# A change to a kernel

A Trainium2 kernel in raw Bass. Each change is traced through the code before it is run; then its result is given, and at the end why.

## The inputs

From the reference program:

~~~python
D_MODEL = 1024
BATCH = 1
SEQ = 256
DEPTH = 2
GRID_W = 64
RMS_EPS = 1e-6
NA_HEADS = 8
NA_HEAD_DIM = 64
NA_WIDTH = NA_HEADS * NA_HEAD_DIM
NA_KR = 8
NA_KC = 16
NA_QC = 16
NA_KCB = 2 * NA_QC
NA_NCB = GRID_W // NA_QC
FN_GROUPS = 8
FN_GROUP_DIM = 64
FN_WIDTH = FN_GROUPS * FN_GROUP_DIM
EVEN_IN = 3 * NA_WIDTH + FN_WIDTH
EVEN_MIX = NA_WIDTH + FN_WIDTH
ML_HEADS = 8
ML_QK_DIM = 64
ML_V_DIM = 128
ML_QK_WIDTH = ML_HEADS * ML_QK_DIM
ML_WIDTH = ML_HEADS * ML_V_DIM
ML_CHUNK = 64
ODD_IN = 2 * ML_QK_WIDTH + 2 * ML_WIDTH + 4 * ML_HEADS
MOE_GROUPS = 4
MOE_EXPERTS_PER_GROUP = 8
MOE_EXPERTS = MOE_GROUPS * MOE_EXPERTS_PER_GROUP
MOE_TOP_K = 2
MOE_FF = 512
MOE_BLOCK = 256
N_EVEN = (DEPTH + 1) // 2
N_ODD = DEPTH // 2
kernel_name = 'hybrid_natten_fnet_mlstm_hmoe_encoder'
_drawn_inputs = setup_inputs
def setup_inputs(seed: int = 0) -> dict:
    key = jax.random.key(seed)
    ks = jax.random.split(key, 21)
    nrm = lambda k, shape, scale: scale * jax.random.normal(k, shape, jnp.float32)
    gate_base = jnp.asarray([0.0, 3.0, 0.0, 3.0], jnp.float32)[None, :, None]
    od_gate_bias = (gate_base + nrm(ks[9], (N_ODD, 4, ML_HEADS), 0.1)).reshape(N_ODD, 4 * ML_HEADS)
    return {
        'x': nrm(ks[0], (BATCH, SEQ, D_MODEL), 1.0),
        'ev_norm': 1.0 + nrm(ks[1], (N_EVEN, D_MODEL), 0.05),
        'ev_w_in': nrm(ks[2], (N_EVEN, D_MODEL, EVEN_IN), D_MODEL ** -0.5),
        'ev_q_gain': 1.0 + nrm(ks[3], (N_EVEN, NA_HEAD_DIM), 0.05),
        'ev_k_gain': 1.0 + nrm(ks[4], (N_EVEN, NA_HEAD_DIM), 0.05),
        'ev_rel_bias': nrm(ks[5], (N_EVEN, NA_HEADS, 2 * NA_KR - 1, 2 * NA_KC - 1), 0.1),
        'ev_w_out': nrm(ks[6], (N_EVEN, EVEN_MIX, D_MODEL), EVEN_MIX ** -0.5),
        'od_norm': 1.0 + nrm(ks[7], (N_ODD, D_MODEL), 0.05),
        'od_w_in': nrm(ks[8], (N_ODD, D_MODEL, ODD_IN), D_MODEL ** -0.5),
        'od_gate_bias': od_gate_bias,
        'od_h_gain': 1.0 + nrm(ks[10], (N_ODD, ML_WIDTH), 0.05),
        'od_w_out': nrm(ks[11], (N_ODD, ML_WIDTH, D_MODEL), ML_WIDTH ** -0.5),
        'moe_norm': 1.0 + nrm(ks[12], (DEPTH, D_MODEL), 0.05),
        'moe_w_rg': nrm(ks[13], (DEPTH, D_MODEL, MOE_GROUPS), D_MODEL ** -0.5),
        'moe_b_rg': nrm(ks[14], (DEPTH, MOE_GROUPS), 0.01),
        'moe_w_re': nrm(ks[15], (DEPTH, D_MODEL, MOE_EXPERTS), D_MODEL ** -0.5),
        'moe_b_re': nrm(ks[16], (DEPTH, MOE_EXPERTS), 0.01),
        'moe_w_gate': nrm(ks[17], (DEPTH, MOE_EXPERTS, D_MODEL, MOE_FF), D_MODEL ** -0.5),
        'moe_w_up': nrm(ks[18], (DEPTH, MOE_EXPERTS, D_MODEL, MOE_FF), D_MODEL ** -0.5),
        'moe_w_down': nrm(ks[19], (DEPTH, MOE_EXPERTS, MOE_FF, D_MODEL), MOE_FF ** -0.5),
    }
def setup_inputs(seed=0):
    import zlib
    import numpy as np
    out = dict(_drawn_inputs(seed))
    spreads = {}
    factors = {}
    for name, (base, spread) in spreads.items():
        noise = np.random.default_rng([zlib.crc32(name.encode()), seed]).standard_normal(out[name].shape)
        drawn = base * np.exp(spread * noise) if base else spread * noise
        out[name] = jnp.asarray(drawn.astype(out[name].dtype))
    for name, factor in factors.items():
        out[name] = (out[name] * factor).astype(out[name].dtype)
    return out
~~~

## The kernel

This version passes the check below. Parts that the changes do not touch are left out, as marked.

~~~python
from contextlib import ExitStack
import numpy as np
import concourse.bass as bass
from concourse import mybir
P = 128
F32 = mybir.dt.float32
I32 = mybir.dt.int32
ALU = mybir.AluOpType
ACT = mybir.ActivationFunctionType
AX = mybir.AxisListType.X
ENG = mybir.EngineType
D = 1024
T = 256
TT = T // P
DC = D // P
# ... lines 16 to 30 left out
QUAD = 4
QUADS = EXPERTS // QUAD
CAP = P // QUAD
MAX_ROUNDS = T // CAP
DN_ROWS = FF // P
COLS = D // QUAD
# ... lines 37 to 45 left out
C_IDENT = 0
C_TRI = C_IDENT + P
# ... lines 48 to 82 left out
    qc = GRID_W - 1 - p % GRID_W
    lo = np.clip(qc - NA_WIN // 2, 0, GRID_W - NA_WIN)
    kc = np.arange(GRID_W)
    ok = (kc[None, :] >= lo[:, None]) & (kc[None, :] < lo[:, None] + NA_WIN)
    l0[:, C0_MASK:C0_SIZE] = np.where(ok, 0.0, NEG)
    l1 = np.zeros((P, C1_SIZE), np.float32)
    s, tt = p[:, None], t[None, :]
    fw0 = np.where(tt >= s, 0.0, NEG)
    bw1 = np.where(tt <= s + P, 0.0, NEG)
    bw0 = np.where(tt[:, :P] <= s, 0.0, NEG)
    fw1 = np.where(tt[:, :P] >= s, 0.0, NEG)
    l1[:, C1_MASK:C1_SEL] = np.concatenate([fw0, bw1, bw0, fw1], axis=1)
    for h in range(HEADS):
        l1[h % 4 * 32 + h, C1_SEL + h * P:C1_SEL + (h + 1) * P] = 1.0
    return common, l0, l1
# ... lines 98 to 105 stand in the diff
    with ctx:
        def sb(name, width, dt=F32):
            return ctx.enter_context(nc.sbuf_tensor(name, [P, width], dt))
        def sem(name):
            return ctx.enter_context(nc.semaphore(name))
        mem = sb("mem", SLOTS * SLOT + AREA)
        x = sb("x", TT * D)
        g_rows = sb("g_rows", P)
        g_cols = sb("g_cols", G_ROWS)
        g_dealt = sb("g_dealt", 3 * DC)
        cst = sb("cst", C_COMMON)
        w_route = sb("w_route", 2 * DC * ROUTE + CR - ROUTE)
        b_route = sb("b_route", 2 * ROUTE)
        w_gates = sb("w_gates", DC * 32)
        b_gates = sb("b_gates", 32)
        small = sb("small", 96)
        extra_i = sb("items_i", 8, I32)
        psum = ctx.enter_context(nc.psum_tensor("psum", [P, 8, 512], F32))
# ... lines 124 to 133 left out
        x3 = x[:, :].rearrange("p (t d) -> p t d", t=TT)
        x_in = slot(6)[:, 0:TT * D].rearrange("p (t d) -> p t d", t=TT)
        def g_norm(n):
            return (g_cols[:, G_EV:G_EV + DC], g_dealt[:, 0:DC], g_dealt[:, 2 * DC:3 * DC], g_dealt[:, DC:2 * DC])[n]
        g_moe = (g_norm(1), g_norm(3))
        def xnT_of(n):
            at = area if n % 2 else slot(4) if n == 0 else slot(3)
            return at[:, 0:DC * T].rearrange("p (c t) -> p c t", c=DC)
        ident = cst[:, C_IDENT:C_TRI]
        tri = cst[:, C_TRI:C_ONES]
        ones = cst[:, C_ONES:C_SLOTID]
        slotid = cst[:, C_SLOTID:C_RANKW]
        rankw = cst[:, C_RANKW:C_THR]
        thr = cst[:, C_THR:C_COMMON]
        fold_r = small[:, 40:40 + ROUTE]
        def bank(b):
            return psum[:, b, :]
        def up_bank(e):
            return 7 if e == STATIC - 1 else 4
        def mbank(b):
            return psum[:, (b + 4) % 8, :]
        def xT_bank(n, p):
            return bank(p + 4 if n == 2 else p)
        n_a = 4 + 2
        n_c = 6 + 2
        ORDER_C = (0, 1, 4, 5, 2, 3)
        BANK_C = (4, 2, 4, 6, 4, 6)
        DENSE = {"A": (0, 1, 2, 3, 9, 10), "C": (8, 9, 10, 0, 1, 2, 7, 8)}
        RING = {"B": tuple(range(SLOTS)), "D": (4, 1, 0, 2, 3, 9, 6, 10, 5, 7, 8)}
        landed = [sem(f"landed_{n}") for n in range(SLOTS)]
        used = {ph: sem(f"used_{ph}") for ph in "ABD"}
        total, arrived = [0] * SLOTS, {}
        for ph, n_loads in (("A", n_a), ("B", PIECES), ("C", n_c), ("D", PIECES)):
            for j in range(n_loads):
                if ph in RING and j // 3 == LOOP_AT:
                    continue
                n = DENSE[ph][j] if ph in DENSE else RING[ph][j % SLOTS]
                total[n] += 32 if ph in RING and j == SLOTS else 16
                arrived[ph, j] = (landed[n], total[n])
        def dense_slot(ph, j):
            return slot(DENSE[ph][j])
# ... lines 175 to 184 left out
        s_load = {n: sem(f"loaded_{n}") for n in
                  ("x", "x_low", "ident", "cst", "lc0", "lc1", "bias", "qkgain", "gains", "gmoe", "route", "gates")}
# ... lines 187 to 199 left out
        s_xTp = sem("xnT_in_psum")
        s_xTv = sem("xnT_copied")
        s_xTa = sem("xnT_copied_act")
        dvc = sem("dve_chain")
        s_out = sem("out_stored")
# ... lines 205 to 242 left out
        both_layers = {n: sem(n) for n in
                       ("logits", "gsub", "gexp", "esub", "eexp", "rank", "count", "mask", "rounds", "sel", "gsel", "disp",
                        "xT_a", "xT_v", "silu", "hT", "gtp", "gtc", "y", "done", "final_a", "final_v")}
        ms = [{**moe_sems(l), **both_layers} for l in range(2)]
# ... lines 247 to 295 left out
        M = {**carve(area[:, 0:DC * T], [("xT", DC * P), ("GT", TT * P), ("y", COLS), ("sg", P), ("h", P),
# ... lines 297 to 332 left out
        xc_lo = [xnT_of(2)[:, 0:DC // 2, t * P:(t + 1) * P] for t in range(TT)]
        xc_hi = [xnT_of(2)[:, DC // 2:DC, t * P:(t + 1) * P] for t in range(TT)]
# ... lines 335 to 359 left out
        def acc(g):
            return bank(g).rearrange("p (t n) -> p t n", t=TT), x3[:, :, g * COLS:(g + 1) * COLS]
        def x_by_rows(g):
            q = COLS // DC
            return x3.rearrange("p t (c q) -> p t q c", c=DC)[:, :, g * q:(g + 1) * q, :]
        def acc_and_x(l, g):
            if l == 1:
                return acc(g)
# ... lines 368 to 370 left out
        def _(sp):
            sp.dma_start(ident, a["c_common"][:, C_IDENT:C_TRI]).then_inc(s_load["ident"], 16)
# ... lines 373 to 407 left out
            def last_and_more(ph, l):
                s = ms[l]
# ... lines 410 to 419 left out
            for n in range(PIECES):
# ... lines 421 to 433 left out
                elif n == 6:
                    sp.wait_ge(s_ssq, 2)
                    sp.wait_ge(s_xTp, 4)
# ... lines 437 to 456 left out
            for n in range(PIECES):
# ... lines 458 to 468 left out
                elif n == 4:
                    sp.wait_ge(s_st, HEADS // 2)
                elif n == 5:
                    sp.wait_ge(s_nu, HEADS // 2)
                elif n == 6:
                    sp.wait_ge(s_nu, HEADS)
                    sp.wait_ge(s_hb, 2 * HEADS)
                elif n == 7:
                    sp.wait_ge(s_nu, HEADS)
                elif n == 8:
                    sp.wait_ge(s_hn, 2 * HEADS)
                    sp.wait_ge(s_hTp, HEADS)
                elif n < 11:
                    sp.wait_ge(s_proj["C"], 3 if n == 9 else 4)
# ... lines 483 to 493 stand in the diff
                return row.rearrange("(o n) -> o n", o=1).broadcast_to([P, n])
            pool.wait_ge(s_load["x"], 16)
            pool.wait_ge(s_load["x_low"], 16)
            for t in range(TT):
                pool.tensor_copy(x3[:, t].rearrange("p (c q) -> p c q", c=DC),
                                 x_in[:, t].rearrange("p (q c) -> p c q", c=DC)).then_inc(s_xd, 1)
            pool.wait_ge(*arrived["A", 3])
            for r in range(2):
                for k in range(BIAS_ROWS):
                    base = (k + 5 - r) * REL_C + (REL_C // 2 - (GRID_W - 1))
                    src = bass.AP(tensor=a["ev_rel_bias"].tensor, offset=base,
                                  ap=[[1, GRID_W], [REL_SIZE, HEADS], [1, GRID_W]])
                    pool.dma_start(bias_a[GRID_W * r:GRID_W * (r + 1), k], src).then_inc(s_load["bias"], 16)
            pool.wait_ge(s_load["bias"], 16 * 2 * BIAS_ROWS)
# ... lines 508 to 550 left out
        def _(act):
# ... lines 552 to 557 left out
            def norm(n):
                for t in range(TT):
# ... lines 560 to 563 left out
                    nc.scalar.activation(SQ[n][:, t * D:(t + 1) * D], (x3 if n else x_in)[:, t], ACT.Square,
# ... lines 565 to 568 left out
            def norm_by_tiles(n):
                act.wait_ge(s_load["gmoe"], 32)
                for t in range(TT):
                    act.wait_ge(s_x, TT * n - 1 + t)
                    nc.scalar.activation(SQ[n][:, t * SQ_STEP:t * SQ_STEP + D], x3[:, t], ACT.Square,
                                         accum_out=small[:, 8 + t:9 + t]).then_inc(s_ssq, 1)
                    act.wait_ge(s_xTp, TURNS_BEFORE[n] + 4 * t + 4)
                    nc.scalar.copy(xnT_of(n)[:, 6:8, t * P:(t + 1) * P],
# ... lines 577 to 585 left out
            def moe(ph, l):
                s = ms[l]
# ... lines 588 to 597 left out
                def last_and_more():
                    act.wait_ge(s["rounds"], l + 1)
                    extra = act.value_load(extra_i[0:1, l:l + 1], min_val=0, max_val=EXPERTS * (MAX_ROUNDS - 1))
                    with act.Fori(0, extra + 1) as i:
# ... lines 602 to 605 left out
                        act.wait_ge(s["more_pe"], i * 4 + 3)
                        nc.scalar.activation(M["sg"], bank(4)[:, 0:P], ACT.Silu).then_inc(s["more_act"], 1)
                        nc.scalar.copy(M["GT"], bank(6)[:, 0:T]).then_inc(s["more_act"], 1)
                        act.wait_ge(s["more_pe"], i * 4 + 4)
                        nc.scalar.copy(M["y"], bank(5)[:, 0:COLS]).then_inc(s["more_act"], 1)
                for e in range(STATIC):
                    if e == LOOP_AT:
                        last_and_more()
                    if e in (0, LOOP_AT):
                        copy_chunks(e // QUAD)
                    act.wait_ge(used[ph], 3 * place(e) + (1 if e == STATIC - 1 else 2))
                    nc.scalar.activation(M["sg"], bank(4)[:, 0:P], ACT.Silu).then_inc(s["silu"], 1)
                    act.wait_ge(s["gtp"], STATIC * l + e + 1)
                    nc.scalar.copy(M["GT"], bank(6)[:, 0:T]).then_inc(s["gtc"], 1)
                    if e % QUAD == QUAD - 1 and e + 1 != LOOP_AT:
# ... lines 621 to 633 stand in the diff
                    act.dma_start(small[64 * half:64 * half + 64, k:k + 1],
                                  a[name].rearrange("o d -> d o")).then_inc(s_load["qkgain"], 16)
            for b in range(2):
                act.wait_ge(used["A"], b + 1)
                nc.scalar.activation(u_block(0, b), mbank(2 * b), ACT.Copy,
                                     scale=inv_rms(0)).then_inc(s_ua["A"], 1)
                if b == 0:
                    act.dma_start(A["lcst"], a["c_layer0"]).then_inc(s_load["lc0"], 16)
                if b == 1:
                    act.wait_ge(s_ua["A"], 2)
                    act.wait_ge(s_uv["A"], 2)
                    nc.scalar.activation(A["sq"].rearrange("p (t n) -> p t n", t=TT), qk_a,
                                         ACT.Square).then_inc(s_qsq, 1)
                    act.wait_ge(s_qms, 1)
                    nc.scalar.activation(A["st"][:, 0:32], A["st"][:, 0:32], ACT.Sqrt).then_inc(s_qrt, 1)
# ... lines 649 to 659 left out
            def copy_f1(c):
                act.wait_ge(s_f1, c + 1)
                nc.scalar.copy(AB[:, c, 0:2 * HALF], mbank(6 + c % 2)[:, 0:2 * HALF]).then_inc(s_f1c, 1)
            def copy_probsT(h):
# ... lines 664 to 666 left out
                nc.scalar.copy(PT_a(h).rearrange("p (g j) -> p g j", j=GRID_W)[:, :, ::-1],
# ... lines 668 to 717 left out
            def sigmoid(k, n):
                act.wait_ge(s_cd, 7 + n)
                part = og[:, :, k * 512:(k + 1) * 512]
                nc.scalar.activation(part, part, ACT.Sigmoid).then_inc(s_og, 1)
# ... lines 722 to 742 left out
            for h in range(HEADS):
                if h == 1:
                    sigmoid(1, 12)
                if h == 3:
                    copy_hT(0)
                forward(h)
                if h:
                    h_roots(h - 1)
                h_squares(h)
                if h == 3:
                    copy_hT(1)
                elif h > 3:
                    copy_hT(h - 2)
            h_roots(HEADS - 1)
# ... lines 757 to 767 stand in the diff
            chain = [0]
            def join(n):
                chain[0] += n
                dve.wait_ge(dvc, chain[0])
            def link(ins):
# ... lines 773 to 783 stand in the diff
                if n == 0:
                    for c in range(DC):
                        dve.wait_ge(s_xTp, c // 4 + 1)
                        V.tensor_scalar(xnT_of(0)[:, c, 0:P], bank(c // 4)[:, c % 4 * P:(c % 4 + 1) * P], g_norm(0)[:, c:c + 1],
                                        None, ALU.mult).then_inc(s_xTv, 1)
                    for k in range(2):
                        dve.wait_ge(s_xTp, TT + k + 1)
                        V.tensor_tensor(xnT_of(0)[:, 4 * k:4 * k + 4, P:T], bank(2 + k).rearrange("p (c t) -> p c t", c=4),
# ... lines 792 to 804 stand in the diff
            def inv_rms(t):
                return small[:, 14 + t:15 + t]
            def root(t):
                return small[:, 12 + t:13 + t]
            def inv_square(t):
                return small[:, 16 + t:17 + t]
            def add_out(ph, nb, t):
                q = 512 // DC
                dve.wait_ge(s_proj[ph], 2 * t + nb + 1)
                dst = x3[:, t].rearrange("p (c q) -> p c q", c=DC)[:, :, nb * q:(nb + 1) * q]
                V.tensor_tensor(dst, dst, bank(4 + 2 * nb + t).rearrange("p (q c) -> p c q", c=DC),
                                ALU.add).then_inc(dvc, 1)
                join(1)
                if nb:
                    dve.sem_inc(s_x, 1)
            def moe(ph, l):
                s = ms[l]
# ... lines 822 to 836 left out
                def copy_tile(t):
                    for p in range(3):
                        dve.wait_ge(s_xTp, TURNS_BEFORE[n] + 4 * t + p + 1)
                        V.tensor_copy(xnT_of(n)[:, 2 * p:2 * p + 2, t * P:(t + 1) * P],
                                      bank(p).rearrange("p (c t) -> p c t", c=2)[:, :, t * P:(t + 1) * P]).then_inc(s_xTv, 1)
# ... lines 842 to 908 left out
                def select(q):
                    for t in range(TT):
                        for k in range(QUAD):
# ... lines 912 to 914 left out
                            ins = V.tensor_scalar(Ss_m[:, t, k], slotid[:, 0:CAP], rk3[:, t, e:e + 1], inv_rms(t),
                                                  ALU.is_equal, ALU.mult)
                            if e in (QUAD * q + QUAD - 1, STATIC - 1):
                                ins.then_inc(s["sel"], 1)
# ... lines 919 to 945 left out
                def gated(src, silu, n, done, up):
# ... lines 947 to 949 left out
                    V.transpose(hT_m, h_m).then_inc(done, 1)
# ... lines 951 to 968 left out
                        dve.wait_ge(s["more_dve"], i * 8 + 7)
                        V.transpose(hT_m, h_m).then_inc(s["more_dve"], 1)
                    dve.wait_ge(s["more_done"], extra + 2)
                for e in range(STATIC):
                    q, k = divmod(e, QUAD)
                    if e == LOOP_AT:
                        last_and_more()
                        select(q)
                        select_gates(e)
                    if k == 0 and q:
                        copy_chunks(q)
                    gated(bank(up_bank(e))[:, P:2 * P], s["silu"], STATIC * l + e + 1, s["hT"], 3 * place(e) + 2)
                    if e + 1 < STATIC and e + 1 != LOOP_AT:
                        dve.wait_ge(s["gtp"], STATIC * l + e + 1)
# ... lines 983 to 995 stand in the diff
                        dve.wait_ge(s["final_a"], 2 * (part + 1))
                        dve.sem_inc(s_x, 1)
            V.memset(mixT_a[:, 0:2, :], 0.0).then_inc(s_warm, 1)
            dve.wait_ge(s_gr, 1)
            V.tensor_copy(g_cols[:, :], mbank(3)[:, 0:G_ROWS]).then_inc(s_gc, 1)
            dve.wait_ge(s_load["ident"], 16)
            V.tensor_tensor(fold_r, ident[:, 0:ROUTE], ident[:, CR:CR + ROUTE], ALU.add).then_inc(s_gc, 1)
            dve.wait_ge(s_gc, 1)
            norm(0)
            x1 = [xnT_of(0)[:, 0:DC // 2, t * P:(t + 1) * P] for t in range(TT)]
            x2 = [xnT_of(0)[:, DC // 2:DC, t * P:(t + 1) * P] for t in range(TT)]
            dve.wait_ge(s_xTv, DC + 2)
            V.tensor_tensor(XS[0], x1[1], x2[1], ALU.add).then_inc(s_xs, 1)
            V.tensor_tensor(XS[2], x1[0], x1[1], ALU.subtract).then_inc(s_xs, 1)
# ... lines 1010 to 1025 left out
            for b in range(3):
                if b == 2:
# ... lines 1028 to 1036 left out
                    def scaled_sum(to, b_, t, add, n, done):
                        dve.wait_ge(s_pp, n)
                        V.scalar_tensor_tensor(to, bank(b_), inv_rms(t), add, ALU.mult, ALU.add).then_inc(done, 1)
# ... lines 1040 to 1117 left out
            st = C["st"]
            def qk_sum(b, t, b_, add, n):
                dve.wait_ge(s_pp, 7 + n)
                V.scalar_tensor_tensor(qkT_c[:, 4 * b:4 * b + 4, t * P:(t + 1) * P], bank(b_).rearrange("p (c t) -> p c t", c=4),
                                       QK_SCALE[b], qkT_c[:, 4 * b:4 * b + 4, add * P:(add + 1) * P],
                                       ALU.mult, ALU.add).then_inc(s_cd, 1)
            def og_sum(t, k, b_, add, n):
                dve.wait_ge(s_pp, 14 + n)
                V.scalar_tensor_tensor(og[:, t, k * 512:(k + 1) * 512], bank(b_), inv_rms(t), add,
                                       ALU.mult, ALU.add).then_inc(s_cd, 1)
            def v_sum(t, k, b_, add, n):
                dve.wait_ge(s_pp, 14 + n)
                V.scalar_tensor_tensor(ve[:, t, 4 * k:4 * k + 4, 0:ML_DV], bank(b_).rearrange("p (h e) -> p h e", h=4),
                                       inv_square(t), ve[:, add[0], 4 * add[1]:4 * add[1] + 4, 0:ML_DV],
                                       ALU.mult, ALU.add).then_inc(s_cd, 1)
# ... lines 1133 to 1139 stand in the diff
            dve.wait_ge(s_cx, 2)
            V.tensor_tensor(XC[3], xc_hi[0], XC[1], ALU.subtract).then_inc(s_cx, 1)
            V.tensor_tensor(XC[2], xc_lo[0], xc_lo[1], ALU.subtract).then_inc(s_cx, 1)
            dve.wait_ge(*arrived["C", 1])
            V.tensor_tensor(TC3, w_k[:, hi], w_k[:, lo], ALU.subtract).then_inc(s_ts, 1)
            dve.wait_ge(s_ts, 5)
            dve.wait_ge(*arrived["C", 0])
            V.tensor_tensor(w_k[:, lo], TC3, w_q[:, lo], ALU.add).then_inc(s_ts, 1)
            dve.wait_ge(s_gp, 1)
            V.tensor_copy(C["parts"], mbank(7)[:, 0:T]).then_inc(s_gpc, 1)
            dve.wait_ge(s_r1, 4)
            qk_sum(0, 0, 1, 1, 2)
            dve.wait_ge(s_ts, 6)
            V.tensor_tensor(w_q[:, hi], w_q[:, hi], w_k[:, lo], ALU.subtract).then_inc(s_ts, 1)
            qk_sum(1, 1, 7, 0, 4)
# ... lines 1155 to 1297 left out
                if h in (1, 2):
                    weigh(2 * h + 2)
                    weigh(2 * h + 3)
            h_mean_squares(HEADS - 1)
            h_normed(HEADS - 1)
            moe("D", 1)
        @block.tensor
        def _(pe):
            def mm(out_, lhsT, rhs, start=True, stop=True):
                return nc.tensor.matmul(out_, lhsT, rhs, start=start, stop=stop)
            def two_chunks_T(to, p, src):
                for c in range(2):
                    for t in range(TT):
                        k = 2 * p + c
# ... lines 1312 to 1326 stand in the diff
                w = dense_slot(ph, j).rearrange("p (c n) -> p c n", c=DC)
                for t in range(TT):
                    for c in range(DC):
                        if t == 0 and chunk0 is not None:
                            pe.wait_ge(chunk_sem, chunk0 + c + 1)
                        if midway is not None and t == 0 and c == DC // 2:
                            midway()
                        last = mm(bank(b0 + t), lhs[:, c, t * P:(t + 1) * P], w[:, c, :], c == 0, c == DC - 1)
                last.then_inc(used[ph], 1)
            def first_x_T(t):
                pe.wait_ge(s_load["x_low" if t else "x"], 16)
                for c in range(DC):
                    ins = nc.tensor.transpose(bank(2 * t + c // 4)[:, c % 4 * P:(c % 4 + 1) * P],
                                              x_in[:, t, c * P:(c + 1) * P], ident)
                    if c % 4 == 3:
                        ins.then_inc(s_xTp, 1)
            def first_block(b0):
                w = dense_slot("A", 0).rearrange("p (c n) -> p c n", c=DC)
                first_x_T(0)
                for t in range(TT):
                    for c in range(DC):
                        if t == 0:
                            pe.wait_ge(s_xTv, c + 1)
                            if c % 2 == 0:
                                pe.wait_ge(*((s_first[c // 2], 16) if c < 6 else arrived["A", 0]))
                        elif c % 4 == 0:
                            pe.wait_ge(s_xTv, DC + c // 4 + 1)
                        last = mm(bank(b0 + t), xnT_of(0)[:, c, t * P:(t + 1) * P], w[:, c, :], c == 0, c == DC - 1)
# ... lines 1355 to 1357 left out
            def logit_parts(l, t):
# ... lines 1359 to 1361 left out
                for c in range(DC):
                    if c == 6:
                        pe.wait_ge(s_xTa, n - 1 + t + 1)
                    elif c % 2 == 0:
                        pe.wait_ge(s_xTv, COPIES_BEFORE[n] + 3 * t + c // 2 + 1)
                    o = c % 2 * CR
                    w = w_route[:, (l * DC + c) * ROUTE:(l * DC + c) * ROUTE + CR]
                    last = mm(bank(6)[o:o + CR, t * P:(t + 1) * P], w, xnT_of(1)[:, c, t * P:(t + 1) * P], c < 2, c >= DC - 2)
                last.then_inc(s_lp, 1)
            def fold_parts(l, t):
                pe.wait_ge(s_lpc, TT * l + t + 1)
                mm(bank(4 + t)[:, 0:ROUTE], parts_m, fold_r).then_inc(ms[l]["logits"], 1)
            mask_m = M["mask"].rearrange("p (t e) -> p t e", t=TT)
            rank, count = bank(4)[:, 288:352], bank(5)[:, 64:96]
            def first_rank(l):
                pe.wait_ge(s_load["cst"], 16)
                pe.wait_ge(ms[l]["mask"], TT * l + 1)
                mm(rank[:, 0:32], tri, mask_m[:, 0]).then_inc(ms[l]["rank"], 1)
            def moe(ph, l):
                s = ms[l]
                x_T_tile(2 * l + 1, 1)
# ... lines 1383 to 1385 left out
                q_g = COLS // DC
                x_runs = x3.rearrange("p t (c q) -> p t c q", c=DC)
                def x_to_sum(g):
                    return mm(bank(g).rearrange("p (t q c) -> p t c q", t=TT, c=DC), ident,
                              x_runs[:, :, :, g * q_g:(g + 1) * q_g])
                def half_to_sum(g, t):
                    return nc.tensor.matmul(bank(g)[:, t * COLS:(t + 1) * COLS].rearrange("p (q c) -> p c q", c=DC), ident,
                                            x_runs[:, t, :, g * q_g:(g + 1) * q_g], start=t == 0, stop=True, skip_group_check=True)
                def gather_first(t):
                    pe.wait_ge(s["sel"], TT * QUADS * l + t + 1)
                    for half in (1, 0):
                        for c in range(4):
                            last = nc.tensor.matmul(bank(6 + half)[:, c * P:(c + 1) * P],
                                                    x3[:, t, (4 * half + c) * P:(4 * half + c + 1) * P],
# ... lines 1400 to 1414 left out
                def gather(out_, c, rhs):
                    for t in range(TT):
                        last = mm(out_, x3[:, t, c * P:(c + 1) * P], rhs[t], t == 0, t == TT - 1)
# ... lines 1418 to 1440 left out
                def down(d_slot, landed_by_row=None):
                    for r in range(DN_ROWS):
                        if landed_by_row is not None and r in landed_by_row:
                            pe.wait_ge(*landed_by_row[r])
                        for g in range(QUAD):
                            last = mm(bank(5)[g * CAP:(g + 1) * CAP, 0:COLS], hT_m[:, r, :],
                                      d_slot[:, r * D + g * COLS:r * D + (g + 1) * COLS], r == 0, r == DN_ROWS - 1)
                    return last
                def gates_T():
                    for t in range(TT):
                        last = nc.tensor.transpose(bank(6)[:, t * P:(t + 1) * P],
                                                   M["Gs"][:, t * P:(t + 1) * P], ident)
                    return last
                def combine(half_done=None):
                    for t in range(TT):
                        for g in range(QUAD):
                            last = nc.tensor.matmul(bank(g)[:, t * COLS:(t + 1) * COLS], M["GT"][g * CAP:(g + 1) * CAP, t * P:(t + 1) * P],
                                                    M["y"][g * CAP:(g + 1) * CAP, :], start=False, stop=True,
                                                    skip_group_check=True)
                        if t == 0 and half_done is not None:
                            last.then_inc(half_done, 1)
                    return last
                def gather_quad(q):
                    pe.wait_ge(s["sel"], TT * (QUADS * l + q + 1))
                    for half in (1, 0):
                        if half == 0:
                            pe.wait_ge(s["gtc"], STATIC * l + QUAD * q)
                        for c in range(4 * half, 4 * half + 4):
                            last = gather(bank(6 + half)[:, c % 4 * P:(c % 4 + 1) * P], c,
                                          [M["Ss"][:, t * P:(t + 1) * P] for t in range(TT)])
                        last.then_inc(s["disp"], 1)
                def last_and_more():
# ... lines 1473 to 1475 left out
                    with pe.Fori(0, extra + 1) as i:
# ... lines 1477 to 1487 left out
                        combine(s["more_slots"]).then_inc(s["more_done"], 1)
                for e in range(STATIC):
# ... lines 1490 to 1493 left out
                    if e == LOOP_AT:
                        pe.wait_ge(s["y"], STATIC * l + e)
                        pe.wait_ge(s["gtc"], STATIC * l + e)
                        combine().then_inc(s["more_done"], 1)
# ... lines 1498 to 1511 left out
                    if e not in (0, LOOP_AT):
                        pe.wait_ge(s["y"], STATIC * l + e)
                        pe.wait_ge(s["gtc"], STATIC * l + e)
                        combine()
                    pe.wait_ge(s["gsel"], TT * (STATIC * l + e + 1))
                    gates_T().then_inc(s["gtp"], 1)
                    if e in APART:
                        pe.wait_ge(*arrived[ph, n + 1])
                        one_half(1, piece_slot(ph, n + 1), k, b_=up_bank(e)).then_inc(used[ph], 1)
                    if k == QUAD - 1 and e + 1 != LOOP_AT:
                        gather_quad(q + 1)
                    pe.wait_ge(s["hT"], STATIC * l + e + 1)
                    if e == STATIC - 1:
                        down(piece_slot(ph, n + 2), {0: (s_hd, 16 * (l + 1)), 2: (s_h3, 16 * (l + 1)),
                                                     3: arrived[ph, n + 2]}).then_inc(used[ph], 1)
                    else:
                        pe.wait_ge(*arrived[ph, n + 2])
# ... lines 1529 to 1535 stand in the diff
            pe.wait_ge(s_load["ident"], 16)
            pe.wait_ge(s_load["gains"], 32)
            nc.tensor.transpose(mbank(3)[:, 0:G_ROWS], g_rows[0:G_ROWS, :], ident[0:G_ROWS, 0:G_ROWS]).then_inc(s_gr, 1)
            first_block(4)
            dense_block("A", 1, xnT_of(0), 6)
            pe.wait_ge(s_gc, 1)
            pe.wait_ge(s_xTv, DC + 2)
            x_lo = [xnT_of(0)[:, 0:DC // 2, t * P:(t + 1) * P] for t in range(TT)]
            x_hi = [xnT_of(0)[:, DC // 2:DC, t * P:(t + 1) * P] for t in range(TT)]
            def product(b_, xs, ws, first, chunks=range(DC // 2)):
                w = ws.rearrange("p (c n) -> p c n", c=DC // 2)
                for c in chunks:
                    last = nc.tensor.matmul(bank(b_), xs[:, c, :], w[:, c, :], start=first and c == 0, stop=True,
                                            skip_group_check=True)
# ... lines 1550 to 1612 left out
            def probs_T(h):
# ... lines 1614 to 1616 left out
                for kt in range(TT):
                    for qt in range(TT):
                        last = nc.tensor.transpose(mbank(4 + h % 2)[:, kt * T + qt * P:kt * T + (qt + 1) * P],
                                                   P_a[:, h % 4, qt, kt * P:(kt + 1) * P], ident)
# ... lines 1621 to 1658 left out
            probs_T(7)
            pe.wait_ge(s_o, HP - 1)
            out_rows(0, 0, range(HP - 1))
            out_rows(1, 0, range(HP - 1))
            times_v(HP - 1)
            out_rows(0, 1, range(HP - 2))
            pe.wait_ge(s_o, HP)
            out_rows(0, 0, (HP - 1,)).then_inc(s_proj["A"], 1)
            out_rows(1, 0, (HP - 1,)).then_inc(s_proj["A"], 1)
            out_rows(0, 1, (HP - 2,))
            x_T_tile(1, 0)
            out_rows(0, 1, (HP - 1,)).then_inc(s_proj["A"], 1)
            logit_parts(0, 0)
            out_rows(1, 1, (0,))
            fold_parts(0, 0)
# ... lines 1674 to 1680 stand in the diff
                w = ws.rearrange("p (c n) -> p c n", c=DC // 2)
                for c in chunks:
                    for k in range(4):
                        last = nc.tensor.matmul(bank(b_)[:, k * P:(k + 1) * P], w[:, c, k * P:(k + 1) * P], xs[:, c, :],
                                                start=first and c == 0 and k == 0, stop=True, skip_group_check=True)
                return last
            pe.wait_ge(*arrived["C", 0])
            for half, w_half, x_half in ((0, w_q[:, lo], xc_lo[0]), (1, w_q[:, hi], xc_hi[0])):
# ... lines 1689 to 1695 stand in the diff
            last.then_inc(s_gp, 1)
            def add_gate_parts():
                pe.wait_ge(s_gpc, 1)
                for t in range(TT):
                    last = mm(mbank(6)[:, t * 32:(t + 1) * 32], C["parts"][:, t * P:(t + 1) * P], C["fold"])
                last.then_inc(s_gt, 1)
            pe.wait_ge(*arrived["C", 1])
            pe.wait_ge(s_cx, 4)
            turned(6, w_k[:, hi], XC[3], True).then_inc(s_pp, 1)
            add_gate_parts()
            pe.wait_ge(s_ts, 5)
            turned(7, TC3, XC[2], True).then_inc(s_pp, 1)
            pe.wait_ge(s_ts, 6)
            turned(5, w_k[:, lo], XC[1], True).then_inc(s_pp, 1)
            pe.wait_ge(s_ts, 7)
# ... lines 1711 to 1716 left out
            for j in range(4):
                for t in range(TT):
                    last = nc.tensor.transpose(mbank(6 + j // 2)[:, (j % 2) * T + t * P:(j % 2) * T + (t + 1) * P],
                                               C["g4"][:, (t * 4 + j) * P:(t * 4 + j + 1) * P], ident)
# ... lines 1721 to 1748 left out
            for k, src in enumerate((a_c, E_c)):
                for d in range(2):
                    for t in range(TT):
                        o = ((k * 2 + d) * TT + t) * 8
                        last = nc.tensor.transpose(mbank(6)[:, o:o + 8], src[0:8, d, t * P:(t + 1) * P], ident[0:8, 0:8])
# ... lines 1754 to 1795 left out
            def head_T(h):
# ... lines 1797 to 1801 left out
                for t in range(TT):
                    last = nc.tensor.transpose(bank(2 + h % 2)[:, t * P:(t + 1) * P],
                                               h_c[:, t, h * ML_DV:(h + 1) * ML_DV], ident)
                last.then_inc(s_hTp, 1)
            def project(h, t, blocks=range(2)):
                if h == 0 and t == 0:
                    pe.wait_ge(*arrived["C", 6])
                    pe.wait_ge(*arrived["C", 7])
                    pe.wait_ge(s_ws, 2 * HEADS)
                pe.wait_ge(s_hTa, h + 1)
                for nb in blocks:
                    w = dense_slot("C", 6 + nb).rearrange("p (c n) -> p c n", c=DC)
                    last = mm(bank(4 + 2 * nb + t), mixT_c[:, h, t * P:(t + 1) * P], w[:, h, :], h == 0, h == HEADS - 1)
                    if h == HEADS - 1:
                        last.then_inc(s_proj["C"], 1)
            pe.wait_ge(s_cg, 1)
            pe.wait_ge(s_cd, 15)
            product(2, XC[0], w_g1[:, lo], True).then_inc(s_pp, 1)
            numerators(0)
            pe.wait_ge(s_cd, 18)
            product(2, XC[3], w_g1[:, hi], False).then_inc(s_pp, 1)
            numerators(1)
            ml_scores(2)
            pe.wait_ge(s_cg, 4)
            pe.wait_ge(s_cd, 17)
            product(3, XC[0], w_v1[:, lo], True).then_inc(s_pp, 1)
            numerators(2)
            ml_scores(3)
            pe.wait_ge(s_cd, 20)
            product(3, XC[3], w_v1[:, hi], False).then_inc(s_pp, 1)
            numerators(3)
# ... lines 1833 to 1840 stand in the diff
            head_T(6)
            project(5, 0)
            project(1, 1, (0,))
            head_T(7)
            project(6, 0)
            project(7, 0)
            project(2, 1, (0,))
            x_T_tile(3, 0)
            project(3, 1, (0,))
            project(4, 1, (0,))
            logit_parts(1, 0)
            project(5, 1, (0,))
            fold_parts(1, 0)
            project(6, 1, (0,))
            project(7, 1, (0,))
            for h in range(3):
                project(h, 1, (1,))
            first_rank(1)
            for h in range(3, HEADS):
                project(h, 1, (1,))
# ... lines 1861 to 1880 left out
~~~

## The check

Each version is built for the chip and then run in the instruction-level simulator with its race detector on. The run must end, and the outputs must be finite and agree with the reference within bounds. A version can fail by a data race, a semaphore race, a deadlock, NaN or inf, wrong values, a read of memory that it has not written, or a refusal by the build. The simulator fills memory that was never written with NaN and refuses most reads of bytes that still belong to an earlier tile.

## Change 1, to the kernel above

~~~diff
--- before.py
+++ after.py
@@ -98,8 +98,8 @@
 AREA = 4128
 SQ_STEP = D + 32
 NORMS_BEFORE = (0, 1, 3, 4)
-TURNS_BEFORE = (0, 4, 12, 16)
-COPIES_BEFORE = (0, 10, 16, 24)
+TURNS_BEFORE = (0, 4, 12, 20)
+COPIES_BEFORE = (0, 10, 16, 32)
 PLACE = (0, 1, 2, 3, 4, 5, 8, 9, 6, 10, 7)
 def build(nc, a, out):
     ctx = ExitStack()
@@ -483,11 +483,13 @@
                 elif n > SLOTS:
                     sp.wait_ge(used["D"], n - SLOTS + 1)
                 expert_piece("D", 1, n)
-            for g in (0, 2):
-                sp.wait_ge(ms[1]["final_v"], 2 * TT + g // 2 + 1)
-                sp.dma_start(out[0].rearrange("(t p) d -> p t d", p=P)[:, :, g * COLS:(g + 1) * COLS],
-                             acc(g)[1]).then_inc(s_out, 16)
-            sp.wait_ge(s_out, 64)
+            def store(eng, t, g):
+                return eng.dma_start(out[0, t * P:(t + 1) * P, g * COLS:(g + 1) * COLS], x3[:, t, g * COLS:(g + 1) * COLS])
+            for t in range(TT):
+                for g in (0, 2):
+                    sp.wait_ge(ms[1]["final_v"], 2 * TT + 2 * t + g // 2 + 1)
+                    store(sp, t, g).then_inc(s_out, 16)
+            sp.wait_ge(s_out, 128)
         @block.gpsimd
         def _(pool):
             def bcast(row, n):
@@ -621,13 +623,11 @@
                         copy_chunks((e + 1) // QUAD)
                     act.wait_ge(used[ph], 3 * place(e) + 3)
                     nc.scalar.copy(M["y"], bank(5)[:, 0:COLS]).then_inc(s["y"], 1)
-                act.wait_ge(s["done"], l + 1)
-                for part in range(TT if l == 0 else 1):
+                for part in range(TT):
+                    act.wait_ge(s["done"], TT * l + part + 1)
                     for g in (1, 3):
                         total_g, x_g = acc_and_x(l, g)
-                        if l == 0:
-                            total_g, x_g = total_g[:, part], x_g[:, part]
-                        nc.scalar.copy(x_g, total_g).then_inc(s["final_a"], 1)
+                        nc.scalar.copy(x_g[:, part], total_g[:, part]).then_inc(s["final_a"], 1)
             norm(0)
             for k, name in enumerate(("ev_q_gain", "ev_k_gain")):
                 for half in range(2):
@@ -757,11 +757,12 @@
             copy_hT(HEADS - 2)
             copy_hT(HEADS - 1)
             moe("D", 1)
-            for g in (1, 3):
-                act.wait_ge(ms[1]["final_a"], 2 * TT + g // 2 + 1)
-                act.dma_start(out[0].rearrange("(t p) d -> p t d", p=P)[:, :, g * COLS:(g + 1) * COLS],
-                              acc(g)[1]).then_inc(s_out, 16)
-            act.wait_ge(s_out, 64)
+            for t in range(TT):
+                for g in (1, 3):
+                    act.wait_ge(ms[1]["final_a"], 2 * TT + 2 * t + g // 2 + 1)
+                    act.dma_start(out[0, t * P:(t + 1) * P, g * COLS:(g + 1) * COLS],
+                                  x3[:, t, g * COLS:(g + 1) * COLS]).then_inc(s_out, 16)
+            act.wait_ge(s_out, 128)
         @block.vector
         def _(dve):
             V = nc.vector
@@ -773,11 +774,12 @@
                 ins.then_inc(dvc, 1)
                 join(1)
             def norm(n):
-                def copy_bank(p):
-                    dve.wait_ge(s_xTp, TURNS_BEFORE[n] + p + 1)
+                def copy_bank(p, t):
+                    dve.wait_ge(s_xTp, TURNS_BEFORE[n] + 4 * t + p + 1)
                     for k in range(2):
                         c = 2 * p + k
-                        V.tensor_scalar(xnT_of(n)[:, c, :], xT_bank(n, p)[:, k * T:(k + 1) * T], g_norm(n)[:, c:c + 1],
+                        o = (k * TT + t) * P
+                        V.tensor_scalar(xnT_of(n)[:, c, t * P:(t + 1) * P], xT_bank(n, p)[:, o:o + P], g_norm(n)[:, c:c + 1],
                                         None, ALU.mult).then_inc(s_xTv, 1)
                 if n == 2:
                     dve.wait_ge(s_load["gmoe"], 32)
@@ -792,13 +794,13 @@
                                         g_norm(0)[:, 4 * k:4 * k + 4].unsqueeze(2).broadcast_to([P, 4, P]),
                                         ALU.mult).then_inc(s_xTv, 1)
                 else:
-                    copy_bank(0)
-                    copy_bank(1)
+                    for p in range(4):
+                        copy_bank(p, 0)
                 dve.wait_ge(s_ssq, 2 * (n + 1))
                 V.tensor_scalar(small[:, 10:12], small[:, 8:10], 1.0 / D, EPS, ALU.mult, ALU.add).then_inc(s_ms, 1)
                 if n == 2:
-                    copy_bank(2)
-                    copy_bank(3)
+                    for p in range(4):
+                        copy_bank(p, 1)
                 dve.wait_ge(s_rt, NORMS_BEFORE[n] + 1)
                 V.reciprocal(small[:, 14:16], small[:, 12:14]).then_inc(s_rs, 1)
                 dve.wait_ge(s_rs, NORMS_BEFORE[n] + 1)
@@ -983,13 +985,11 @@
                         select_gates(e + 1)
                     if k == 1 and q + 1 < QUADS and e + 3 != LOOP_AT:
                         select(q + 1)
-                dve.wait_ge(s["done"], l + 1)
-                for part in range(TT if l == 0 else 1):
+                for part in range(TT):
+                    dve.wait_ge(s["done"], TT * l + part + 1)
                     for g in (0, 2):
                         total_g, x_g = acc_and_x(l, g)
-                        if l == 0:
-                            total_g, x_g = total_g[:, part], x_g[:, part]
-                        V.tensor_copy(x_g, total_g).then_inc(s["final_v"], 1)
+                        V.tensor_copy(x_g[:, part], total_g[:, part]).then_inc(s["final_v"], 1)
                 if l == 0:
                     for part in range(TT):
                         dve.wait_ge(s["final_v"], 2 * (part + 1))
@@ -1133,7 +1133,7 @@
             V.reduce_sum(C["fold"], ident.rearrange("p (g n) -> p n g", g=4), AX)
             V.tensor_tensor(small[:, 16:18], small[:, 14:16], small[:, 14:16], ALU.mult).then_inc(s_r2, 1)
             link(V.memset(C["g4"], 0.0))
-            dve.wait_ge(s_xTv, COPIES_BEFORE[2] + DC)
+            dve.wait_ge(s_xTv, COPIES_BEFORE[2] + 2 * DC)
             V.tensor_tensor(XC[0], xc_lo[1], xc_hi[1], ALU.add).then_inc(s_cx, 1)
             dve.wait_ge(s_cx, 1)
             V.tensor_tensor(XC[1], XC[0], xc_lo[0], ALU.subtract).then_inc(s_cx, 1)
@@ -1312,15 +1312,12 @@
                         last = nc.tensor.transpose(to[:, (2 * c + t) * P:(2 * c + t + 1) * P],
                                                    src[:, t, k * P:(k + 1) * P], ident)
                 return last
-            def x_T(n):
-                for t in range(TT):
-                    x_T_tile(n, t, n % 2 or t)
-            def x_T_tile(n, t, tell=True):
+            def x_T_tile(n, t):
                 pe.wait_ge(s_x, TT * n - 1 + t)
                 for c in range(DC):
                     o = (c % 2 * TT + t) * P
                     ins = nc.tensor.transpose(xT_bank(n, c // 2)[:, o:o + P], x3[:, t, c * P:(c + 1) * P], ident)
-                    if tell and c % 2:
+                    if c % 2:
                         ins.then_inc(s_xTp, 1)
             def dense_block(ph, j, lhs, b0, chunk0=None, chunk_sem=s_xTv, midway=None):
                 pe.wait_ge(*arrived[ph, j])
@@ -1529,7 +1526,7 @@
                         down(piece_slot(ph, n + 2)).then_inc(used[ph], 1)
                 pe.wait_ge(s["y"], STATIC * (l + 1))
                 pe.wait_ge(s["gtc"], STATIC * (l + 1))
-                combine().then_inc(s["done"], 1)
+                combine(s["done"]).then_inc(s["done"], 1)
             pe.wait_ge(s_warm, 1)
             for _ in range(2):
                 mm(bank(6).rearrange("p (c t) -> p c t", c=2), mixT_a[:, 0, 0:P], mixT_a[:, 0:2, :])
@@ -1674,7 +1671,7 @@
             out_rows(1, 1, range(1, HP - 1))
             out_rows(1, 1, (HP - 1,)).then_inc(s_proj["A"], 1)
             moe("B", 0)
-            x_T(2)
+            x_T_tile(2, 0)
             pe.wait_ge(s_load["gates"], 32)
             wg = w_gates[:, :].rearrange("p (c n) -> p c n", c=DC)
             def turned(b_, ws, xs, first, chunks=range(DC // 2)):
@@ -1689,7 +1686,10 @@
                 for c in range(DC // 2):
                     pe.wait_ge(s_xTv, COPIES_BEFORE[2] + half * 4 + c + 1)
                     last = turned(half, w_half, x_half, True, (c,))
+                    if half == 0 and c == 0:
+                        x_T_tile(2, 1)
                 last.then_inc(s_pp, 1)
+            pe.wait_ge(s_xTv, COPIES_BEFORE[2] + 2 * DC)
             for c in range(DC):
                 o = c % 4 * 32
                 last = mm(mbank(7)[o:o + 32, 0:T], wg[:, c, :], xnT_of(2)[:, c, :], c < 4, c >= 4)
@@ -1833,8 +1833,8 @@
             head_T(0)
             head_T(1)
             for h in range(4, HEADS):
+                project(h - 4, 0)
                 numerators(h)
-                project(h - 4, 0)
                 head_T(h - 2)
             project(4, 0)
             project(0, 1, (0,))
~~~

### Trace

1. Diff in order.
- `TURNS_BEFORE[3]` 16→20, `COPIES_BEFORE[3]` 24→32: bases for `s_xTp` and `s_xTv`.
- SP and ACT output stores: one per tile and quarter, waits on `final_v`/`final_a`, `s_out` total 64→128.
- ACT and DVE ends of `moe`: per part, a wait on `s["done"]` at `TT * l + part + 1`, then copies of banks 0..3 by half.
- DVE `norm(2)`: `copy_bank(p, t)` copies one tile from banks 4..7.
- DVE `XC` wait: `COPIES_BEFORE[2] + 2 * DC`.
- PE: `x_T` removed; `x_T_tile` always tells.
- PE: `combine(s["done"])` now increments `done` after t=0 as well.
- PE: `x_T_tile(2, 0)` first, `x_T_tile(2, 1)` inside the `turned` loop, plus a wait before the gate products.
- PE: `project(h - 4, 0)` moves ahead of `numerators(h)`.

2. Counts. `x_T_tile(2, t)` increments `s_xTp` at odd c, so 4 per tile and 8 in all. With base 12, norm 3 starts at 20, which is the new constant. DVE makes 4 banks × 2 chunks × 2 tiles = 16 copies, so `s_xTv` goes 16→32. Both constants agree with the new code.

3. Stores. Layer 0 raises `final_v` to 4 (two parts, g 0 and 2). Layer 1 raises it to 5, 6, 7, 8 in the order (t0,g0), (t0,g2), (t1,g0), (t1,g2). The SP waits are 4 + 2t + g//2 + 1 = 5, 6, 7, 8, so each store follows its own copy. ACT's waits on `final_a` for g 1 and 3 give the same values. Eight stores of 16 make 128. Each store reads the natural columns of `x3[:, t]`, the same region that `acc(g)` names. The stores close.

4. `done` counts. The t=0 pass reaches `if t == 0 and half_done is not None: last.then_inc(half_done, 1)`, and the returned instruction of t=1 adds another. Layer 0 gives 1, 2; layer 1 gives 3, 4. Waits are `TT * l + part + 1` = 1, 2 and 3, 4. Only PE increments it, and matmuls complete in program order, so no wait can be met by the wrong half.

5. What may run between `done`=1 and `done`=2? In `combine`, t=0 writes `bank(g)[:, 0:256]` for g = 0, 1, 2, 3 and signals on g=3. PE has no wait before t=1, where it writes `bank(0)[:, 256:512]`, then banks 1, 2, 3. On `done`=1, DVE runs `V.tensor_copy(x_g[:, part], total_g[:, part])` for g=0: it reads bank 0, columns 0..255, all 128 partitions. ACT reads bank 1 in the same way.

Are bytes shared? No: columns 0..255 against 256..511. Is the bank shared? A bank is 2 KiB, 512 fp32, and `bank(g)` is `psum[:, g, :]`, so both halves lie in one bank and in the same four quadrants. The Trainium skill, page "PSUM — Partial Sum Buffer", states that a TensorE write and a VectorE or ScalarE access to one bank × quadrant at the same time is a collision, even at disjoint columns, and that the hardware does not arbitrate.

6. Does any line order them? The four t=1 matmuls follow the t=0 matmuls directly on PE's queue; no semaphore makes PE wait for `final_v` or `final_a`. The readers wait only for `done` at 1, which t=1 does not gate. So the t=1 writes to banks 0..3 and the part-0 reads of banks 0..3 are unordered. The old code waited for the single `done` after both halves, so there no PE write to these banks was outstanding. This is an open PSUM bank conflict, met first at the end of `moe("B", 0)` and again in layer 1.

The existing `combine(s["more_slots"])` also signals midway, but the lines that consume `more_slots` are left out. They do not bear on the unordered pair above.

7. Norm 2 has the same shape. `xT_bank(2, p)` is banks 4..7. For tile 0, chunk c goes to columns 0..127 or 256..383 of bank 4 + c//2; tile 1 goes to 128..255 or 384..511 of the same banks. PE's condition before `x_T_tile(2, 1)` is `s_xTv` ≥ 16 + 0 + 0 + 1 = 17, meaning DVE's first copy (c=0, bank 4). The seven other tile-0 copies still have to read bank 4 (c=1) and banks 5, 6, 7. Is there another gate? `s_x` ≥ 2·2 − 1 + 1 = 4 concerns `x3` only. So PE writes bank 4 columns 128..255 while DVE may read bank 4 columns 256..383. This is a second unordered pair. Afterwards tile-1 copies of bank p + 4 wait for 12 + 4 + p + 1, which orders only the tile-1 bytes.

8. Progress in norm 2: DVE's `copy_bank(p, 0)` needs `s_xTp` 13..16, all from `x_T_tile(2, 0)`; the first copy gives 17 and lets PE issue tile 1. The half-1 products wait up to 16 + 4 + 3 + 1 = 24, all eight tile-0 copies, which are the columns `xc_lo[0]` and `xc_hi[0]` use. The gate products wait for 32. ACT's lines for `norm(2)` are partly left out. No cycle shows in the printed lines.

9. The swap. `project(0, 0)` needs `s_hTa` ≥ 1: ACT's `copy_hT(0)` comes before `forward(3)`, and `head_T(0)` is already issued. `project(1, 0)` at h=5 needs `copy_hT(1)`, after `h_squares(3)`; `numerators(3)` and `head_T(1)` precede it. `project(2, 0)` at h=6 needs `copy_hT(2)` in ACT's trip 4, behind `numerators(4)` and `head_T(2)`, both issued. `project(3, 0)` at h=7 matches with trip 5. It writes banks 4 and 6; the banks of `numerators` are left out, so that part stays undecided, and no printed line shows a failure.

10. Weighing. Counts, store regions and progress hold. Two unordered same-bank pairs remain: banks 0..3 between `combine` t=1 and the part-0 copies, and banks 4..7 between `x_T_tile(2, 1)` and tile-0 copies. The first is met earlier, at layer 0's end, with no ordering on any schedule. The bytes are disjoint, so wrong values are the weaker forecast; a race report on a PSUM bank is the expected first failure.

Verdict before the run: it fails with a data race (chance of passing: 8 in 100).

### Result

The version failed with a data race.

~~~text
PsumBankConflict: PSUM bank conflict (core 0): DVE READ(psum) and the earlier PE WRITE(psum) both use PSUM bank 0, partitions 0-31, and nothing orders them: the earlier instruction is PE instruction #2320 and engine DVE is only synchronized with PE instructions through #2319.
Prior Instruction I-5897 :  PE Matmult out=[dt.float32@psum_set+256:[[4096, 128], [1, 256]]] in=[dt.float32@mem_set+46336:[[49184, 32], [1, 256]], dt.float32@mem_set+46208:[[49184, 32], [1, 128]]] start_tensor_calc=False stop_tensor_calc=True tile_size=(32, 128) tile_position=(0, 0) 
Current Instruction I-2174 : DVE TensorCopy wait:S[done]>=1 out=[dt.float32@x_set:[[2048, 128], [1, 32], [128, 8]]] in=[dt.float32@psum_set:[[4096, 128], [1, 256]]]  update:S[final_v]++1
~~~

## Trying a fix

Steps 5 and 6 found it: PE #2320, Matmult I-5897 at `psum_set+256`, is `combine`'s t=1 write to bank 0; DVE's I-2174, released by `S[done]>=1`, is the part-0 `tensor_copy`, synchronized only through #2319. Step 7's pair in banks 4 to 7 needs ordering too.

~~~diff
--- before.py
+++ after.py
@@ -1316,4 +1316,6 @@
                 pe.wait_ge(s_x, TT * n - 1 + t)
                 for c in range(DC):
+                    if n == 2 and t and c % 2 == 0:
+                        pe.wait_ge(s_xTv, COPIES_BEFORE[2] + c + 2)
                     o = (c % 2 * TT + t) * P
                     ins = nc.tensor.transpose(xT_bank(n, c // 2)[:, o:o + P], x3[:, t, c * P:(c + 1) * P], ident)
@@ -1449,7 +1451,9 @@
                                                    M["Gs"][:, t * P:(t + 1) * P], ident)
                     return last
-                def combine(half_done=None):
+                def combine(half_done=None, final=False):
                     for t in range(TT):
                         for g in range(QUAD):
+                            if final and t:
+                                pe.wait_ge(s["final_a" if g % 2 else "final_v"], 2 * TT * l + g // 2 + 1)
                             last = nc.tensor.matmul(bank(g)[:, t * COLS:(t + 1) * COLS], M["GT"][g * CAP:(g + 1) * CAP, t * P:(t + 1) * P],
                                                     M["y"][g * CAP:(g + 1) * CAP, :], start=False, stop=True,
@@ -1527,5 +1531,5 @@
                 pe.wait_ge(s["y"], STATIC * (l + 1))
                 pe.wait_ge(s["gtc"], STATIC * (l + 1))
-                combine(s["done"]).then_inc(s["done"], 1)
+                combine(s["done"], True).then_inc(s["done"], 1)
             pe.wait_ge(s_warm, 1)
             for _ in range(2):
~~~

Each t=1 matmul now follows the part-0 copy of its own bank: counts 1 and 2 in layer 0, 5 and 6 in layer 1. Tile-1 transposes wait for 18, 20, 22 and 24 copies, all of tile 0, so no printed cycle forms. The change keeps its per-tile order. The remaining risk lies in left-out lines: the banks of `numerators` around the moved `project`, and any count that depended on the old totals. Passing is more likely than not. Chance of passing: 69 in 100.

The patched version passed the check.

The pass confirms that the two sets of waits leave no unordered bank use that the check reports. The transpose waits were not tested alone, and the patched version was not run on a chip. Their counts 18, 20, 22 and 24 include the 16 copies made before this norm, so they stand for 2, 4, 6 and 8 tile-0 copies. The patch cures the fault and keeps `done` per tile. It gives up the overlap of a t=1 write with the part-0 copy of its own bank, and of tile-1 transposes with tile-0 copies of theirs.

## Why change 1 failed

The deciding rule is in the PSUM page of the Trainium skill: two engines on one bank × quadrant must be ordered, whatever the columns. The page makes it a hardware error, with mostly wrong data for colliding reads, when the two accesses overlap in time, so a run on a chip could end with that error and wrong values too (not run). Before the change, one `done` after both passes kept the copies behind every write.

The trace in hindsight. Steps 5 and 6 decided it. Step 5 relied on `acc_and_x` for layer 0, partly left out; the message's read of 256 elements confirms the region.

Step 7's second pair, tile-1 transposes against tile-0 copies in banks 4 to 7, was never reported, since the first message ended the run. It follows from the printed lines, and the patched version orders it.

Step 9 left the banks of `numerators` open. It also passed over the waits of `project(0, 0)` on `arrived["C", 6]`, `arrived["C", 7]` and `s_ws`; the lines that raise `s_ws` are left out. The swap stands in the patched version, and its pass settles both points for the simulator only. Step 8's ACT lines for the norm were partly left out; the same pass covers progress.

To carry over. When a signal lets one engine start on PSUM before another has finished there, check whether the accesses still to come share a bank × quadrant with nothing ordering them; disjoint columns do not help, while another bank or another quadrant does.
